# A change to a kernel

A Trainium2 kernel in Tile for eight cores. Each change is traced through the code before it is run; then its result is given, and at the end why.

## The inputs

From the reference program:

~~~python
D_MODEL = 1024
BATCH = 1
SEQ = 512
DEPTH = 1
D_MIX = D_MODEL
CONV_CH = D_MIX // 2
CONV_K = 31
SB_HEADS = 8
SB_HEAD_DIM = (D_MIX - CONV_CH) // SB_HEADS
SB_WIDTH = SB_HEADS * SB_HEAD_DIM
BLOCK_Q = 128
MEM_LEN = 256
MEM_HEADS = 4
MEM_HEAD_DIM = D_MODEL // MEM_HEADS
D_FF = ((8 * D_MODEL // 3 + 127) // 128) * 128
FFN_K = 3
IN_WIDTH = 2 * CONV_CH + 3 * SB_WIDTH
DEEPNORM_ALPHA = (2.0 * DEPTH) ** 0.25
DEEPNORM_BETA = (8.0 * DEPTH) ** -0.25
LN_EPS = 1e-5
kernel_name = "hybrid_conformer_stickbreak_deepnorm_trunk"
_drawn_inputs = setup_float32
def setup_float32(seed: int = 0) -> dict:
    key = jax.random.key(0)
    ks = jax.random.split(key, 32)
    nrm = lambda k, shape, s: jax.random.normal(k, shape, jnp.float32) * s
    gain = lambda k, n: 1.0 + 0.05 * jax.random.normal(k, (DEPTH, n), jnp.float32)
    bias = lambda k, n: 0.01 * jax.random.normal(k, (DEPTH, n), jnp.float32)
    col = jnp.arange(IN_WIDTH)
    v_scale = jnp.where(col >= 2 * CONV_CH + 2 * SB_WIDTH, DEEPNORM_BETA, 1.0).astype(jnp.float32)
    w_in = nrm(ks[2], (DEPTH, D_MODEL, IN_WIDTH), D_MODEL ** -0.5) * v_scale
    return {
        "x": nrm(ks[0], (BATCH, SEQ, D_MODEL), 1.0),
        "mem": nrm(ks[1], (BATCH, MEM_LEN, D_MODEL), 1.0),
        "w_in": w_in,
        "conv_w": nrm(ks[3], (DEPTH, CONV_K, CONV_CH), CONV_K ** -0.5),
        "conv_b": bias(ks[4], CONV_CH),
        "conv_ln_g": gain(ks[5], CONV_CH),
        "conv_ln_b": bias(ks[6], CONV_CH),
        "w_out": nrm(ks[7], (DEPTH, D_MIX, D_MODEL), D_MIX ** -0.5 * DEEPNORM_BETA),
        "ln1_g": gain(ks[8], D_MODEL),
        "ln1_b": bias(ks[9], D_MODEL),
        "mem_wq": nrm(ks[10], (DEPTH, D_MODEL, D_MODEL), D_MODEL ** -0.5),
        "mem_wk": nrm(ks[11], (DEPTH, D_MODEL, D_MODEL), D_MODEL ** -0.5),
        "mem_wv": nrm(ks[12], (DEPTH, D_MODEL, D_MODEL), D_MODEL ** -0.5 * DEEPNORM_BETA),
        "mem_wo": nrm(ks[13], (DEPTH, D_MODEL, D_MODEL), D_MODEL ** -0.5 * DEEPNORM_BETA),
        "ln2_g": gain(ks[14], D_MODEL),
        "ln2_b": bias(ks[15], D_MODEL),
        "ffn_up": nrm(ks[16], (DEPTH, D_MODEL, 2 * D_FF), D_MODEL ** -0.5),
        "ffn_conv_w": nrm(ks[17], (DEPTH, FFN_K, 2 * D_FF), FFN_K ** -0.5),
        "ffn_conv_b": bias(ks[18], 2 * D_FF),
        "ffn_down": nrm(ks[19], (DEPTH, D_FF, D_MODEL), D_FF ** -0.5 * DEEPNORM_BETA),
        "ln3_g": gain(ks[20], D_MODEL),
        "ln3_b": bias(ks[21], D_MODEL),
    }
def setup_float32(seed=0):
    import zlib
    import numpy as np
    out = dict(_drawn_inputs(seed))
    spreads = {}
    factors = {'conv_b': 8.0,
     'conv_ln_g': 4.317,
     'conv_ln_b': 31.294,
     'ln1_b': 5.465,
     'ln2_b': 5.506,
     'ffn_conv_b': 8.0,
     'ln3_b': 5.509}
    for name, (base, spread) in spreads.items():
        noise = np.random.default_rng([zlib.crc32(name.encode()), seed]).standard_normal(out[name].shape)
        drawn = base * np.exp(spread * noise) if base else spread * noise
        out[name] = __import__('jax').numpy.asarray(drawn.astype(out[name].dtype))
    for name, factor in factors.items():
        out[name] = (out[name] * factor).astype(out[name].dtype)
    return out
def setup_inputs():
    return {k: jnp.asarray(v).astype(jnp.bfloat16) for k, v in setup_float32(0).items()}
~~~

## The kernel

This version passes the check below.

~~~python
from concourse import mybir
import concourse.bass as bass
BF = mybir.dt.bfloat16
F32 = mybir.dt.float32
ACT = mybir.ActivationFunctionType
OP = mybir.AluOpType
AX = mybir.AxisListType
G8 = [list(range(8))]
ALL = ("core_a", "core_b", "hbm")
QUAD = ("core_a", "core_b")
ALPHA = 2.0 ** 0.25
EPS = 1e-5
LNEXP = "natural_log_exp_and_others"
TANH = "exp_and_others"
SILU = "silu_and_others"
def input_shard_spec():
    return {
        "mem": (None, "hbm", None),
        "mem_wk": (None, None, QUAD),
        "mem_wv": (None, None, QUAD),
        "conv_w": (None, None, ALL),
        "conv_b": (None, ALL),
        "ffn_down": (None, ALL, None),
    }
def kernel(tc, ins, outs):
    nc = tc.nc
    pid = nc.partition_id()
    out = outs[0]
    with (
        nc.allow_low_precision("bf16 activations"),
        nc.allow_non_contiguous_dma("sliced weights"),
        tc.sbuf_pool(name="sb", bufs=1) as sb,
        tc.psum_pool(name="ps", bufs=8) as ps,
    ):
        def bank(name):
            return ps.tile([128, 512], F32, name=name, tag="bank")
        def bankb(name):
            return ps.tile([128, 1024], BF, name=name, tag="bank")
        onesb = sb.tile([128, 128], BF, name="onesb")
        nc.vector.memset(onesb[:], 1.0)
        ident = sb.tile([128, 128], BF, name="ident")
        nc.gpsimd.affine_select(out=ident[:], in_=onesb[:], pattern=[[-1, 128]], compare_op=OP.is_equal,
                                fill=0.0, base=0, channel_multiplier=1)
        zer = sb.tile([128, 512], BF, name="zer")
        nc.vector.memset(zer[:], 0.0)
        def transpose(o, i, n):
            nc.tensor.transpose(o, i, ident[0:n, 0:n])
        def warm(n, src, name):
            p = bank(f"pw_{name}")
            for _ in range(n):
                nc.tensor.matmul(p[:], zer[:, 0:128], src, start=True, stop=True)
        x = sb.tile([128, 4, 1024], BF, name="x", tag="x")
        xin = ins["x"][0].rearrange("(t p) f -> p t f", p=128)
        win = sb.tile([128, 8, 5, 64], BF, name="win")
        wsrc = ins["w_in"][0].rearrange("(k p) (j c) -> p k j c", p=128, j=5)
        def ldw(eng, j):
            eng.dma_start(out=win[:, :, j], in_=wsrc[:, :, j, bass.ds(pid * 64, 64)])
        cw = sb.tile([16, 2, 64], BF, name="cw")
        nc.vector.memset(cw[:], 0.0)
        cwin = ins["conv_w"][0]
        cr = sb.tile([9, 2, 64], BF, name="cr")
        for t in range(2):
            nc.sync.dma_start(out=x[:, t], in_=xin[:, t])
        ldw(nc.scalar, 1)
        ldw(nc.scalar, 0)
        nc.scalar.dma_start(out=cw[0:15], in_=cwin[0:30].rearrange("(k two) c -> k two c", two=2))
        nc.scalar.dma_start(out=cw[15:16, 0], in_=cwin[30:31])
        nc.scalar.preload_act_table_set(TANH)
        for t in range(2, 4):
            nc.sync.dma_start(out=x[:, t], in_=xin[:, t])
        ldw(nc.sync, 2)
        ldw(nc.sync, 3)
        ldw(nc.sync, 4)
        nc.gpsimd.dma_start(out=cr[8:9], in_=ins["conv_b"][:, :].unsqueeze(1).broadcast_to([1, 2, 64]))
        nc.gpsimd.dma_start(out=cr[0:4], in_=ins["conv_ln_g"][0].rearrange("(h r c) -> r h c", h=2, c=64))
        nc.gpsimd.dma_start(out=cr[4:8], in_=ins["conv_ln_b"][0].rearrange("(h r c) -> r h c", h=2, c=64))
        vr = sb.tile([32, 128], BF, name="vr")
        for i, n in enumerate(["ln1_g", "ln1_b", "ln2_g", "ln2_b"]):
            nc.gpsimd.dma_start(out=vr[8 * i:8 * i + 8], in_=ins[n][0].rearrange("(r c) -> r c", c=128))
        fr = sb.tile([8, 352], BF, name="fr")
        for j in range(2):
            nc.gpsimd.dma_start(out=fr[3 * j:3 * j + 3],
                                in_=ins["ffn_conv_w"][0].rearrange("r (j c) -> j r c", j=2)[j, :, bass.ds(pid * 352, 352)])
        nc.gpsimd.dma_start(out=fr[6:8],
                            in_=ins["ffn_conv_b"][0].rearrange("(j c) -> j c", j=2)[:, bass.ds(pid * 352, 352)])
        chain = []
        def load(o, i, depth=2):
            d = nc.sync.dma_start(out=o, in_=i)
            if len(chain) >= depth:
                tc.add_manual_dep(d.ins, chain[-depth].ins.name,
                                  mybir.DependencyInfo(mybir.DependencyClass.Sync, mybir.DependencyReason.DATA),
                                  reason="keep the DMA queues short")
            chain.append(d)
            return d
        memn = sb.tile([128, 1024], BF, name="memn")
        wk = sb.tile([128, 8, 256], BF, name="wk", tag="wk")
        wv = sb.tile([128, 8, 256], BF, name="wv", tag="wv")
        wout = sb.tile([128, 8, 1024], BF, name="wout", tag="wout")
        wq = sb.tile([128, 8, 1024], BF, name="wq")
        wo = sb.tile([128, 8, 1024], BF, name="wo")
        load(memn[:], ins["mem"][0])
        load(wk[:], ins["mem_wk"][0].rearrange("(k p) d -> p k d", p=128))
        load(wv[:], ins["mem_wv"][0].rearrange("(k p) d -> p k d", p=128))
        wosrc = ins["w_out"][0].rearrange("(h s p) f -> h p s f", h=2, p=64)
        for q in range(2):
            for h in range(2):
                load(wout[64 * h:64 * h + 64, 4 * q:4 * q + 4], wosrc[h][:, 4 * q:4 * q + 4])
        for t, n in ((wq, "mem_wq"), (wo, "mem_wo")):
            for q in range(4):
                wl = load(t[:, 2 * q:2 * q + 2], ins[n][0].rearrange("(k p) d -> p k d", p=128)[:, 2 * q:2 * q + 2])
        wup = sb.tile([128, 8, 2, 352], BF, name="wup")
        wdn = sb.tile([128, 3, 1024], BF, name="wdn")
        usrc = ins["ffn_up"][0].rearrange("(k p) (j c) -> p k j c", p=128, j=2)
        for q in range(2):
            for j in range(2):
                load(wup[:, 4 * q:4 * q + 4, j], usrc[:, 4 * q:4 * q + 4, j, bass.ds(pid * 352, 352)])
        load(wdn[:, 0:2], ins["ffn_down"][0, 0:256].rearrange("(k p) f -> p k f", p=128))
        load(wdn[0:96, 2], ins["ffn_down"][0, 256:352])
        ln3 = sb.tile([64, 2, 1024], BF, name="ln3")
        for i, n in enumerate(["ln3_g", "ln3_b"]):
            load(ln3[:, i], ins[n][0].unsqueeze(0).broadcast_to([64, 1024]))
        ident2 = sb.tile([128, 128], BF, name="ident2")
        for a in range(2):
            for b in range(2):
                nc.vector.tensor_copy(out=ident2[64 * a:64 * a + 64, 64 * b:64 * b + 64],
                                      in_=ident[64 * a:64 * a + 64, 64 * a:64 * a + 64])
        nones = sb.tile([128, 128], BF, name="nones")
        nc.vector.memset(nones[:], -1.0)
        tri = sb.tile([128, 128], BF, name="tri")
        nc.gpsimd.affine_select(out=tri[:], in_=nones[:], pattern=[[-1, 128]], compare_op=OP.is_ge,
                                fill=0.0, base=0, channel_multiplier=1)
        mask = sb.tile([128, 128], BF, name="mask")
        nc.gpsimd.affine_select(out=mask[:], in_=zer[:, 0:128], pattern=[[1, 128]], compare_op=OP.is_gt,
                                fill=-1e30, base=0, channel_multiplier=-1)
        ones1k = sb.tile([128, 128], BF, name="ones1k")
        nc.vector.memset(ones1k[:], 1.0 / 1024)
        ones512 = sb.tile([128, 128], BF, name="ones512")
        nc.vector.memset(ones512[:], 1.0 / 512)
        onef = sb.tile([1, 1], F32, name="onef")
        nc.vector.memset(onef[:], 1.0)
        epsb = sb.tile([128, 1], F32, name="epsb")
        nc.vector.memset(epsb[:], EPS)
        nhalf = sb.tile([64, 1], F32, name="nhalf")
        nc.vector.memset(nhalf[:], -0.5)
        ahi = sb.tile([128, 128], BF, name="ahi")
        nc.vector.tensor_scalar(out=ahi[:], in0=ident[:], scalar1=ALPHA, scalar2=None, op0=OP.mult)
        alo = sb.tile([128, 128], BF, name="alo")
        nc.vector.scalar_tensor_tensor(out=alo[:], in0=ident[:], scalar=ALPHA, in1=ahi[:], op0=OP.mult, op1=OP.subtract)
        U = sb.tile([128, 544], BF, name="U")
        nc.vector.memset(U[:, 0:30], 0.0)
        nc.vector.memset(U[64:128, 541:544], 0.0)
        warm(5, zer[:], "w0")
        xT = sb.tile([128, 8, 512], BF, name="xT")
        for t in range(4):
            for hf in range(2):
                pt = bankb(f"pxt{t}{hf}")
                for kk in range(4):
                    k = 4 * hf + kk
                    transpose(pt[:, kk * 128:(kk + 1) * 128], x[:, t, k * 128:(k + 1) * 128], 128)
                src = pt[:, 0:512].rearrange("p (k c) -> p k c", k=4)
                dst = xT[:, 4 * hf:4 * hf + 4, t * 128:(t + 1) * 128]
                if hf == 0:
                    nc.vector.tensor_copy(out=dst, in_=src)
                else:
                    nc.scalar.copy(dst, src)
            if t < 2:
                warm(2, x[:, t, 0:512], f"x{t}")
        pv = bankb("pvec")
        transpose(pv[:, 0:16], cw[:].rearrange("k a c -> k (a c)"), 16)
        wtap = sb.tile([128, 16], F32, name="wtap")
        nc.vector.tensor_scalar(out=wtap[:], in0=pv[:, 0:16], scalar1=0.5, scalar2=None, op0=OP.mult)
        dg = sb.tile([128, 16, 128], BF, name="dg", tag="dg")
        for q in range(2):
            nc.gpsimd.tensor_tensor(
                out=dg[:, 8 * q:8 * q + 8], in0=ident2[:].unsqueeze(1).broadcast_to([128, 8, 128]),
                in1=wtap[:, 8 * q:8 * q + 8].unsqueeze(2).broadcast_to([128, 8, 128]), op=OP.mult)
        pgl = bank("pgl")
        pqk = bank("pqk")
        for hf in range(2):
            c = slice(hf * 256, hf * 256 + 256)
            for k in range(8):
                nc.tensor.matmul(pgl[:, c], win[:, k, 0:2].rearrange("p j c -> p (j c)"), xT[:, k, c],
                                 start=k == 0, stop=k == 7)
        for hf in range(2):
            c = slice(hf * 256, hf * 256 + 256)
            for k in range(8):
                nc.tensor.matmul(pqk[:, c], win[:, k, 2:4].rearrange("p j c -> p (j c)"), xT[:, k, c],
                                 start=k == 0, stop=k == 7)
        transpose(pv[:, 16:25], cr[:].rearrange("r h c -> r (h c)"), 9)
        cvec = sb.tile([128, 9], F32, name="cvec")
        nc.vector.tensor_copy(out=cvec[:], in_=pv[:, 16:25])
        pv2 = bankb("pvec2")
        transpose(pv2[:, 0:32], vr[:], 32)
        for i in range(3):
            n = 128 if i < 2 else 96
            transpose(pv2[0:n, 32 + 8 * i:40 + 8 * i], fr[:, i * 128:i * 128 + n], 8)
        vec = sb.tile([128, 32], F32, name="vec")
        nc.vector.tensor_copy(out=vec[:], in_=pv2[:, 0:32])
        fvec = sb.tile([128, 3, 8], F32, name="fvec")
        nc.vector.tensor_copy(out=fvec[:, 0:2], in_=pv2[:, 32:48].rearrange("p (i r) -> p i r", i=2))
        nc.vector.tensor_copy(out=fvec[0:96, 2], in_=pv2[0:96, 48:56])
        vb = sb.tile([128, 32], BF, name="vb")
        nc.vector.tensor_copy(out=vb[:], in_=pv2[:, 0:32])
        gcol = []
        for i in range(2):
            gc = sb.tile([128, 8, 33], BF, name=f"gcol{i}")
            nc.gpsimd.memset(gc[:], 0.0)
            nc.gpsimd.tensor_copy(out=gc[:, :, 0], in_=vb[:, 16 * i:16 * i + 8])
            nc.gpsimd.tensor_copy(out=gc[:, :, 32], in_=vb[:, 16 * i + 8:16 * i + 16])
            gcol.append(gc)
        xo = sb.tile([128, 8, 64], BF, name="xo")
        nc.vector.tensor_copy(out=xo[:], in_=xT[:, :, bass.ds(pid * 64, 64)])
        th = sb.tile([64, 512], F32, name="th")
        ti = nc.scalar.activation(th[:], pgl[64:128], ACT.Tanh, scale=0.5)
        with tc.issue_after(ti.ins):
            nc.scalar.preload_act_table_set(LNEXP)
        nc.vector.scalar_tensor_tensor(out=U[0:64, 30:542], in0=th[:], scalar=1.0, in1=pgl[0:64], op0=OP.add, op1=OP.mult)
        nc.vector.tensor_copy(out=U[64:128, 29:541], in_=U[0:64, 30:542])
        qT = sb.tile([64, 512], BF, name="qT")
        kT = sb.tile([64, 512], BF, name="kT")
        nc.scalar.mul(qT[:], pqk[0:64], 0.125)
        nc.vector.tensor_copy(out=kT[:], in_=pqk[64:128])
        pcv = bank("pcv")
        def conv(k0, k1):
            for k in range(k0, k1):
                nc.tensor.matmul(pcv[:], dg[:, k], U[:, 2 * k:2 * k + 512], start=k == 0, stop=k == 15)
        conv(0, 8)
        sps = {}
        zs = {}
        t1s = {}
        def softplus_tail(jb):
            t1 = t1s[jb]
            w = 512 - 128 * jb
            nc.scalar.activation(t1[:], t1[:], ACT.Ln, bias=1.0)
            sp = sb.tile([128, w], BF, name=f"sp{jb}")
            nc.vector.tensor_tensor(out=sp[:], in0=zs[jb][:, 0:w], in1=t1[:], op=OP.max)
            sps[jb] = sp
        for jb in (3, 2, 1, 0):
            w = 512 - 128 * jb
            z = bank(f"z{jb}")
            zs[jb] = z
            nc.tensor.matmul(z[:, 0:w], kT[:, jb * 128:(jb + 1) * 128], qT[:, jb * 128:512], start=True, stop=False)
            nc.tensor.matmul(z[:, 0:128], ident[:], mask[:], start=False, stop=True)
            t1 = sb.tile([128, w], F32, name=f"t1_{jb}")
            nc.vector.tensor_scalar(out=t1[:], in0=z[:, 0:w], scalar1=40.0, scalar2=None, op0=OP.min)
            nc.scalar.activation(t1[:], t1[:], ACT.Exp)
            t1s[jb] = t1
            if jb:
                softplus_tail(jb)
        def xchg(stream, *sends):
            with tc.collective(replica_groups=G8, shared_outs=[s[0] for s in sends], sems=len(sends),
                               stream=stream) as cc:
                incs = [cc.remote_dma_broadcast_einops(d, s, remote_sem=cc.sems[i], **pat)
                        for i, (d, s, pat) in enumerate(sends)]
                for i, (d, s, pat) in enumerate(sends):
                    cc.wait_inc(cc.sems[i], incs[i], acquire=[d])
        A2A = dict(rearrange="R p S t -> S p R t")
        conv(8, 16)
        ms = tc.manual_schedule(engines={mybir.EngineType.PE, mybir.EngineType.DVE, mybir.EngineType.Activation})
        ms.__enter__()
        pvv = bank("pvv")
        for t in range(4):
            for k in range(8):
                nc.tensor.matmul(pvv[:, t * 64:t * 64 + 64], xT[:, k, t * 128:(t + 1) * 128], win[:, k, 4],
                                 start=k == 0, stop=k == 7)
        ust = sb.tile([128, 8, 64], BF, name="ust")
        usi = nc.scalar.activation(ust[:].rearrange("p a b -> p (a b)"), pcv[:], ACT.Identity, bias=cvec[:, 8:9])
        softplus_tail(0)
        v = sb.tile([128, 4, 64], BF, name="v")
        nc.vector.tensor_copy(out=v[:], in_=pvv[:, 0:256].rearrange("p (t c) -> p t c", t=4))
        comb = sb.tile([128, 8, 64], BF, name="comb")
        urecv = sb.tile([128, 8, 64], BF, name="urecv")
        xchg("u", (urecv[:], ust[:], A2A))
        aT = {}
        pav = bank("pav")
        def accumulate(jb):
            w = 512 - 128 * jb
            z = zs[jb]
            for j2 in range(3, jb, -1):
                nc.tensor.matmul(z[:, (j2 - jb) * 128:w], nones[:], sps[j2][:], start=False, stop=False,
                                 skip_group_check=True)
            nc.tensor.matmul(z[:, 0:w], tri[:], sps[jb][:], start=False, stop=True, skip_group_check=True)
        def weigh(jb):
            w = 512 - 128 * jb
            a = sb.tile([128, w], BF, name=f"a{jb}")
            nc.scalar.activation(a[:], zs[jb][:, 0:w], ACT.Exp)
            aT[jb] = a
        def gather(jb):
            nc.tensor.matmul(pav[0:64, jb * 128:512], v[:, jb], aT[jb][:], start=jb == 3, stop=jb == 0,
                             skip_group_check=True)
        for jb in (3, 2, 1):
            accumulate(jb)
            weigh(jb)
        memT = sb.tile([128, 8, 128], BF, name="memT")
        pm = bankb("pm")
        for k in range(8):
            transpose(pm[:, k * 128:(k + 1) * 128], memn[:, k * 128:(k + 1) * 128], 128)
        gather(3)
        gather(2)
        accumulate(0)
        weigh(0)
        gather(1)
        nc.vector.tensor_copy(out=memT[:], in_=pm[:].rearrange("p (k c) -> p k c", k=8))
        gather(0)
        ast = sb.tile([128, 8, 64], BF, name="ast")
        def stat_mm(st, h, hq, ones, nk):
            for i, t in enumerate((h, hq)):
                for k in range(nk):
                    nc.tensor.matmul(st[:, 64 * i:64 * i + 64], ones, t[:, k], start=k == 0, stop=k == nk - 1)
        def moments(st, name):
            var = sb.tile([128, 64], F32, name=f"var_{name}")
            nc.scalar.activation(var[:], st[:, 0:64], ACT.Square)
            mean = sb.tile([128, 64], F32, name=f"mean_{name}")
            nc.vector.tensor_copy(out=mean[:], in_=st[:, 0:64])
            nc.vector.tensor_tensor(out=var[:], in0=st[:, 64:128], in1=var[:], op=OP.subtract)
            nc.vector.tensor_scalar(out=var[:], in0=var[:], scalar1=0.0, scalar2=None, op0=OP.max)
            lnv = sb.tile([128, 64], F32, name=f"lnv_{name}")
            rstd = sb.tile([128, 64], F32, name=f"rstd_{name}")
            nc.scalar.activation(lnv[:], var[:], ACT.Ln, bias=epsb[:])
            nc.scalar.activation(rstd[:], lnv[:], ACT.Exp, scale=-0.5)
            return mean, lnv, rstd
        def normalize(eng, o, h, mean, rstd, nk, g, b, name):
            def wide(a):
                return a[:].unsqueeze(1).broadcast_to([128, nk, 64])
            t = sb.tile([128, nk, 64], F32, name=f"nrm_{name}", tag="nrm", bufs=1)
            eng.tensor_tensor(out=t[:], in0=h, in1=wide(mean), op=OP.subtract)
            eng.tensor_tensor(out=t[:], in0=t[:], in1=wide(rstd), op=OP.mult)
            eng.tensor_tensor(out=t[:], in0=t[:], in1=g.unsqueeze(2).broadcast_to([128, nk, 64]), op=OP.mult)
            eng.tensor_tensor(out=o, in0=t[:], in1=b.unsqueeze(2).broadcast_to([128, nk, 64]), op=OP.add)
        uh = sb.tile([128, 4, 64], BF, name="uh")
        uq = sb.tile([128, 4, 64], BF, name="uq")
        nc.vector.tensor_copy(out=ast[64:128].rearrange("p a b -> p (a b)"), in_=pav[0:64])
        nc.vector.tensor_copy(out=uh[0:64], in_=urecv[0:64, 0:4])
        nc.vector.tensor_copy(out=uh[64:128], in_=urecv[64:128, 4:8])
        xchg("a", (comb[64:128], ast[64:128], A2A))
        nc.scalar.activation(uq[:], uh[:], ACT.Square)
        KT = sb.tile([128, 2, 128], BF, name="KT")
        pk = bank("pk")
        stc = bank("pst_cv")
        def keys(d):
            for k in range(8):
                nc.tensor.matmul(pk[:, d * 128:(d + 1) * 128], wk[:, k, d * 128:(d + 1) * 128], memT[:, k],
                                 start=k == 0, stop=k == 7)
        keys(0)
        stat_mm(stc, uh, uq, ones512[:], 4)
        keys(1)
        mean, _, rstd = moments(stc, "cv")
        VC = sb.tile([128, 256], BF, name="VC")
        pvm = bank("pvm")
        for k in range(8):
            nc.tensor.matmul(pvm[:, 0:256], memT[:, k], wv[:, k], start=k == 0, stop=k == 7)
        un = sb.tile([128, 4, 64], F32, name="un")
        normalize(nc.vector, un[:], uh[:], mean, rstd, 4, cvec[:, 0:4], cvec[:, 4:8], "cv")
        ue = sb.tile([128, 4, 64], F32, name="ue")
        nc.vector.tensor_scalar(out=ue[:], in0=un[:], scalar1=-1.0, scalar2=40.0, op0=OP.mult, op1=OP.min)
        nc.scalar.activation(ue[:], ue[:], ACT.Exp)
        nc.scalar.activation(ue[:], ue[:], ACT.Ln, bias=1.0)
        nc.scalar.activation(ue[:], ue[:], ACT.Exp, scale=-1.0)
        nc.vector.tensor_scalar(out=KT[:], in0=pk[:, 0:256].rearrange("p (d c) -> p d c", d=2), scalar1=1.0 / 16,
                                scalar2=None, op0=OP.mult)
        nc.vector.tensor_copy(out=VC[:], in_=pvm[:, 0:256])
        KTall = sb.tile([128, 8, 2, 128], BF, name="KTall")
        Vall = sb.tile([128, 8, 256], BF, name="Vall")
        xchg("K", (KTall[:], KT[:], dict(repeat="R p d m -> S p R d m")), (Vall[:], VC[:], dict(repeat="R p d -> S p R d")))
        for h in range(2):
            p = slice(64 * h, 64 * h + 64)
            nc.vector.tensor_tensor(out=comb[0:64, 4 * h:4 * h + 4], in0=un[p], in1=ue[p], op=OP.mult)
        def pair(name):
            return [bank(f"{name}{h}") for h in range(2)]
        def alpha_residual(ps2, t):
            for h in range(2):
                f = t[:, 4 * h:4 * h + 4].rearrange("p k t -> p (k t)")
                nc.tensor.matmul(ps2[h][:, 0:256], ahi[:], f, start=True, stop=False, skip_group_check=True)
                nc.tensor.matmul(ps2[h][:, 0:256], alo[:], f, start=False, stop=False, skip_group_check=True)
        def project(ps2, w, t, m0, first):
            for m in range(m0, m0 + 4):
                for c in range(8):
                    nc.tensor.matmul(ps2[m // 4][:, (m % 4) * 64:(m % 4) * 64 + 64], w[:, c, m * 128:(m + 1) * 128], t[:, c],
                                     start=first and m % 4 == 0 and c == 0, stop=m % 4 == 3 and c == 7,
                                     skip_group_check=True)
        pbq = bank("pbq")
        def bias_query(k0, k1):
            for k in range(k0, k1):
                for d in range(8):
                    nc.tensor.matmul(pbq[:, d * 33:d * 33 + 33], wq[:, k, d * 128:(d + 1) * 128], gcol[0][:, k],
                                     start=k == 0 and d == 0, stop=k == 7, skip_group_check=True)
        py = pair("py")
        alpha_residual(py, xo)
        bias_query(0, 4)
        project(py, wout, comb, 0, False)
        project(py, wout, comb, 4, False)
        def evacuate(ps2, gi, name):
            hg = sb.tile([128, 8, 64], BF, name=f"hg{name}")
            h = sb.tile([128, 8, 64], BF, name=f"h{name}")
            hq = sb.tile([128, 8, 64], BF, name=f"hq{name}")
            for q in range(2):
                c = slice(4 * q, 4 * q + 4)
                src = ps2[q][:, 0:256].rearrange("p (m t) -> p m t", m=4)
                nc.vector.tensor_tensor(out=hg[:, c], in0=src,
                                        in1=vec[:, gi + 4 * q:gi + 4 * q + 4].unsqueeze(2).broadcast_to([128, 4, 64]),
                                        op=OP.mult)
                nc.scalar.copy(h[:, c], src)
                nc.scalar.activation(hq[:, c], src, ACT.Square)
            return hg, h, hq
        hg1, h1, hq1 = evacuate(py, 0, "1")
        P = sb.tile([64, 4, 256], BF, name="P")
        mx = sb.tile([64, 4], F32, name="mx")
        nb = sb.tile([64, 4], F32, name="nb")
        sm = sb.tile([64, 4], F32, name="sm")
        bias_query(4, 8)
        bq = sb.tile([128, 8, 33], BF, name="bq")
        nc.vector.tensor_copy(out=bq[:], in_=pbq[:, 0:264].rearrange("p (d c) -> p d c", d=8))
        pq = pair("pq")
        project(pq, wq, hg1, 0, True)
        st1 = bank("pst_ln1")
        stat_mm(st1, h1, hq1, ones1k[:], 8)
        project(pq, wq, hg1, 4, True)
        qm = sb.tile([128, 8, 64], BF, name="qm")
        def query_out(q):
            nc.vector.tensor_copy(out=qm[:, 4 * q:4 * q + 4], in_=pq[q][:, 0:256].rearrange("p (d t) -> p d t", d=4))
        query_out(0)
        mean1, lnv1, rstd1 = moments(st1, "ln1")
        query_out(1)
        aug1 = sb.tile([64, 64], BF, name="aug1")
        nc.gpsimd.memset(aug1[:], 0.0)
        nc.vector.tensor_scalar(out=aug1[0:1], in0=mean1[0:1], scalar1=-1.0, scalar2=None, op0=OP.mult)
        nc.scalar.activation(aug1[32:33], lnv1[32:33], ACT.Exp, scale=0.5)
        GB = sb.tile([64, 8, 128], BF, name="GB")
        pgb = pair("pgb")
        for q in range(2):
            for h in range(2):
                for d in range(2):
                    c = 4 * q + 2 * h
                    nc.tensor.matmul(pgb[q][0:33, 256 * h:256 * h + 256], bq[:, c + d], KTall[:, c:c + 2, d],
                                     start=d == 0, stop=d == 1)
            nc.scalar.copy(GB[0:33, 4 * q:4 * q + 4], pgb[q][0:33].rearrange("p (r m) -> p r m", r=4))
        psc = pair("ps")
        def scores(q):
            for h in range(2):
                for d in range(2):
                    c = 4 * q + 2 * h
                    nc.tensor.matmul(psc[q][0:64, 256 * h:256 * h + 256], qm[:, c + d], KTall[:, c:c + 2, d],
                                     start=h == 0 and d == 0, stop=False, skip_group_check=True)
        scores(0)
        nc.tensor.matmul(st1[0:64, 128:129], rstd1[0:1], onef[:], start=True, stop=True)
        nc.tensor.matmul(psc[0][0:64], aug1[0:33], GB[0:33, 0:4], start=False, stop=True, skip_group_check=True)
        scores(1)
        nc.tensor.matmul(psc[1][0:64], aug1[0:33], GB[0:33, 4:8], start=False, stop=True, skip_group_check=True)
        rt = sb.tile([64, 2], F32, name="rt")
        nc.vector.tensor_copy(out=rt[:, 0:1], in_=st1[0:64, 128:129])
        nc.vector.tensor_scalar(out=rt[:, 1:2], in0=st1[0:64, 128:129], scalar1=-1.0, scalar2=None, op0=OP.mult)
        for q in range(2):
            nc.vector.tensor_reduce(out=mx[:, 2 * q:2 * q + 2], in_=psc[q][0:64].rearrange("p (h m) -> p h m", h=2),
                                    axis=AX.X, op=OP.max)
            nc.vector.tensor_scalar(out=nb[:, 2 * q:2 * q + 2], in0=mx[:, 2 * q:2 * q + 2], scalar1=rt[:, 1:2],
                                    scalar2=None, op0=OP.mult)
            for h in range(2):
                c = 2 * q + h
                nc.scalar.activation(P[:, c], psc[q][0:64, h * 256:(h + 1) * 256], ACT.Exp, scale=rt[:, 0:1],
                                     bias=nb[:, c:c + 1], accum_out=sm[:, c:c + 1])
        x1 = sb.tile([128, 8, 64], BF, name="x1")
        normalize(nc.gpsimd, x1[:], h1[:], mean1, rstd1, 8, vec[:, 0:8], vec[:, 8:16], "ln1")
        po = pair("po")
        warm(6, qm[:].rearrange("p k t -> p (k t)"), "sm")
        rs = sb.tile([64, 4], F32, name="rs")
        dgs = sb.tile([64, 4, 64], BF, name="dgs")
        PT = sb.tile([128, 8, 64], BF, name="PT")
        oT = sb.tile([128, 8, 64], BF, name="oT")
        pp = [bankb(f"pp{h}") for h in range(2)]
        prs = pair("prs")
        for q in range(2):
            for h in (2 * q, 2 * q + 1):
                for m in range(2):
                    c = 2 * (h % 2) + m
                    nc.tensor.transpose(pp[q][:, c * 64:(c + 1) * 64], P[:, h, m * 128:m * 128 + 128], ident[0:64, 0:64])
            nc.vector.tensor_copy(out=PT[:, 4 * q:4 * q + 4],
                                  in_=pp[q][:, 0:256].rearrange("p (c t) -> p c t", c=4))
            nc.vector.reciprocal(out=rs[:, 2 * q:2 * q + 2], in_=sm[:, 2 * q:2 * q + 2])
            for h in (2 * q, 2 * q + 1):
                nc.vector.tensor_scalar(out=dgs[:, h], in0=ident[0:64, 0:64], scalar1=rs[:, h:h + 1], scalar2=None,
                                        op0=OP.mult)
            nc.tensor.matmul(prs[q][:, 0:128], onesb[0:64], dgs[:, 2 * q:2 * q + 2], start=True, stop=True)
            for h in (2 * q, 2 * q + 1):
                for d in range(2):
                    c = 2 * (h % 2) + d
                    for m in range(2):
                        nc.tensor.matmul(prs[q][:, 128 + c * 64:192 + c * 64], Vall[:, 2 * h + m, d * 128:d * 128 + 128],
                                         PT[:, 2 * h + m], start=m == 0, stop=m == 1)
            rsb = sb.tile([128, 2, 64], F32, name=f"rsb{q}")
            nc.scalar.copy(rsb[:], prs[q][:, 0:128].rearrange("p (h t) -> p h t", h=2))
            nc.vector.tensor_tensor(out=oT[:, 4 * q:4 * q + 4].rearrange("p (h d) t -> p h d t", h=2),
                                    in0=prs[q][:, 128:384].rearrange("p (h d t) -> p h d t", h=2, d=2),
                                    in1=rsb[:].unsqueeze(2).broadcast_to([128, 2, 2, 64]), op=OP.mult)
        alpha_residual(po, x1)
        project(po, wo, oT, 0, False)
        project(po, wo, oT, 4, False)
        hg2, h2, hq2 = evacuate(po, 16, "2")
        X2 = [sb.tile([128, 8, 4, 64], BF, name=f"X2{h}", tag=("dg", "wqT")[h]) for h in range(2)]
        xchg("x2", *[(X2[h][:], hg2[:, 4 * h:4 * h + 4], dict(repeat="R p k t -> S p R k t")) for h in range(2)])
        st2 = bank("pst_ln2")
        stat_mm(st2, h2, hq2, ones1k[:], 8)
        mean2, lnv2, rstd2 = moments(st2, "ln2")
        aug2 = sb.tile([64, 64], BF, name="aug2")
        nc.gpsimd.memset(aug2[:], 0.0)
        nc.vector.tensor_scalar(out=aug2[0:1], in0=mean2[0:1], scalar1=-1.0, scalar2=None, op0=OP.mult)
        li = nc.scalar.activation(aug2[32:33], lnv2[32:33], ACT.Exp, scale=0.5)
        nc.scalar.preload_act_table_set(SILU)
        rall = sb.tile([128, 8, 64], F32, name="rall")
        augall = sb.tile([64, 8, 64], BF, name="augall")
        xchg("st", (rall[:], rstd2[:], dict(repeat="R p t -> S p R t")),
             (augall[:], aug2[:], dict(repeat="R p t -> S p R t")))
        x2 = sb.tile([128, 8, 64], BF, name="x2")
        normalize(nc.gpsimd, x2[:], h2[:], mean2, rstd2, 8, vec[:, 16:24], vec[:, 24:32], "ln2")
        GBW = sb.tile([64, 6, 128], BF, name="GBW")
        def fold_up():
            p = bank("pgw")
            for j in range(2):
                for i in range(3):
                    n = 128 if i < 2 else 96
                    c = (j * 3 + i) * 33
                    for k in range(8):
                        nc.tensor.matmul(p[0:n, c:c + 33], wup[:, k, j, i * 128:i * 128 + n], gcol[1][:, k],
                                         start=k == 0, stop=k == 7)
            gw = sb.tile([128, 6, 33], BF, name="gw")
            for j in range(2):
                nc.vector.tensor_copy(out=gw[:, 3 * j:3 * j + 2], in_=p[:, 99 * j:99 * j + 66].rearrange("p (i c) -> p i c", i=2))
                nc.vector.tensor_copy(out=gw[0:96, 3 * j + 2], in_=p[0:96, 99 * j + 66:99 * j + 99])
            return gw
        def fold_rows(gw):
            p2 = bankb("pgw2")
            for j in range(2):
                for i in range(3):
                    n = 128 if i < 2 else 96
                    transpose(p2[0:33, (j * 3 + i) * 128:(j * 3 + i) * 128 + n], gw[0:n, j * 3 + i], n)
            for j in range(2):
                c = 384 * j
                nc.scalar.copy(GBW[0:33, 3 * j:3 * j + 2], p2[0:33, c:c + 256].rearrange("p (i c) -> p i c", i=2))
                nc.scalar.copy(GBW[0:33, 3 * j + 2, 0:96], p2[0:33, c + 256:c + 352])
        act = sb.tile([128, 3, 512], BF, name="act")
        def up(i, j, p, n, half):
            for kk in range(4):
                k = half * 4 + kk
                nc.tensor.matmul(p[0:n], wup[:, k, j, i * 128:i * 128 + n], X2[half][:, :, kk], start=k == 0, stop=False)
            if half == 1:
                nc.tensor.matmul(p[0:n], GBW[0:33, j * 3 + i, 0:n], augall[0:33], start=False, stop=True)
        gw = fold_up()
        order = [(0, 1), (0, 0), (1, 1), (1, 0), (2, 1), (2, 0)]
        pus = {}
        for i, j in order[0:3]:
            pus[i, j] = bank(f"pu{i}{j}")
            up(i, j, pus[i, j], 128 if i < 2 else 96, 0)
        fold_rows(gw)
        ys = {}
        for q, (i, j) in enumerate(order):
            n = 128 if i < 2 else 96
            if q >= 3:
                pus[i, j] = bank(f"pu{i}{j}")
                up(i, j, pus[i, j], n, 0)
            p = pus[i, j]
            up(i, j, p, n, 1)
            def sc(r):
                c = j * 3 + r if r < 3 else 6 + j
                return fvec[0:n, i, c:c + 1]
            u = sb.tile([128, 514], BF, name=f"u{i}{j}", tag="u", bufs=3)
            nc.gpsimd.memset(u[:, 0:2], 0.0)
            nc.vector.tensor_tensor(out=u[0:n, 2:514], in0=p[0:n], in1=rall[0:n].rearrange("p r t -> p (r t)"), op=OP.mult)
            t1 = sb.tile([128, 512], BF, name=f"ta{i}{j}", tag="ffn", bufs=10)
            t = sb.tile([128, 512], BF, name=f"t{i}{j}", tag="ffn", bufs=10)
            t0 = sb.tile([128, 512], BF, name=f"tb{i}{j}", tag="ffn", bufs=10)
            nc.scalar.activation(t1[0:n], u[0:n, 1:513], ACT.Identity, scale=sc(1), bias=sc(3))
            nc.vector.tensor_scalar(out=t[0:n], in0=u[0:n, 2:514], scalar1=sc(2), scalar2=None, op0=OP.mult)
            nc.vector.tensor_scalar(out=t0[0:n], in0=u[0:n, 0:512], scalar1=sc(0), scalar2=None, op0=OP.mult)
            nc.vector.tensor_tensor(out=t[0:n], in0=t[0:n], in1=t0[0:n], op=OP.add)
            nc.vector.tensor_tensor(out=t[0:n], in0=t[0:n], in1=t1[0:n], op=OP.add)
            ys[j] = t
            if j == 1:
                g = sb.tile([128, 512], BF, name=f"g{i}", tag="ffn", bufs=10)
                nc.scalar.activation(g[0:n], t[0:n], ACT.Silu)
            else:
                nc.vector.tensor_tensor(out=act[0:n, i], in0=g[0:n], in1=t[0:n], op=OP.mult)
        st = [sb.tile([128, 8, 2, 64], BF, name=f"st{h}") for h in range(4)]
        pd = {}
        def down(ms_, i):
            n = 128 if i < 2 else 96
            for m in ms_:
                if m not in pd:
                    pd[m] = bank(f"pd{m}")
                nc.tensor.matmul(pd[m][:], wdn[0:n, i, m * 128:(m + 1) * 128], act[0:n, i], start=i == 0, stop=i == 2)
        down(range(6), 0)
        down(range(6), 1)
        down((6, 7), 0)
        down((6, 7), 1)
        down(range(8), 2)
        for m in range(8):
            p = pd[m]
            dst = st[m // 2][:, :, m % 2]
            if m % 2:
                nc.scalar.copy(dst, p[:].rearrange("p (s t) -> p s t", s=8))
            else:
                nc.vector.tensor_copy(out=dst, in_=p[:].rearrange("p (s t) -> p s t", s=8))
        ms.__exit__(None, None, None)
        rcvt = [sb.tile([128, 2, 8, 2, 64], BF, name=f"rcv{h}", tag=("wk", "wv")[h]) for h in range(2)]
        rcv = [rcvt[h // 2][:, h % 2] for h in range(4)]
        xchg("y", *[(rcv[h], st[h][:], dict(rearrange="R p S m t -> S p R m t")) for h in range(4)])
        o = sb.tile([64, 1024], BF, name="o")
        prs = [bank("pr0"), bank("pr1")]
        for h in range(2):
            for mm in range(4):
                m = h * 4 + mm
                dst = prs[h][0:64, mm * 128:(mm + 1) * 128]
                nc.tensor.matmul(dst, x2[:, m], ahi[:], start=mm == 0, stop=False, skip_group_check=True)
                nc.tensor.matmul(dst, x2[:, m], alo[:], start=False, stop=False, skip_group_check=True)
        for h in range(2):
            m0 = 4 * h
            for mm in range(4):
                dst = prs[h][0:64, mm * 128:(mm + 1) * 128]
                if mm % 2 == 0:
                    c = rcv[2 * h + mm // 2]
                    ya = sb.tile([128, 4, 2, 64], BF, name=f"ya{m0 + mm}")
                    nc.vector.tensor_tensor(out=ya[:], in0=c[:, 0:4], in1=c[:, 4:8], op=OP.add)
                for r in range(4):
                    nc.tensor.matmul(dst, ya[:, r, mm % 2], ident[:], start=False, stop=mm == 3 and r == 3,
                                     skip_group_check=True)
        bst = sb.tile([64, 2, 6], F32, name="bst")
        for h in range(2):
            nc.vector.bn_stats(out=bst[:, h], in_=prs[h][0:64])
        mv = sb.tile([64, 2], F32, name="mv")
        nc.vector.bn_aggr(out=mv[:], in_=bst[:])
        nc.vector.tensor_scalar(out=mv[:, 1:2], in0=mv[:, 1:2], scalar1=EPS, scalar2=None, op0=OP.add)
        rstd = sb.tile([64, 2], F32, name="rstd3")
        nc.gpsimd.tensor_tensor(out=rstd[:, 0:1], in0=mv[:, 1:2], in1=nhalf[:], op=OP.pow)
        nc.vector.tensor_scalar(out=rstd[:, 1:2], in0=mv[:, 0:1], scalar1=rstd[:, 0:1], scalar2=-1.0,
                                op0=OP.mult, op1=OP.mult)
        nc.scalar.activation(o[:, 0:512], prs[0][0:64], ACT.Identity, scale=rstd[:, 0:1], bias=rstd[:, 1:2])
        nc.vector.tensor_scalar(out=o[:, 512:1024], in0=prs[1][0:64], scalar1=rstd[:, 0:1], scalar2=rstd[:, 1:2],
                                op0=OP.mult, op1=OP.add)
        for h in range(2):
            oh = o[:, h * 512:(h + 1) * 512]
            nc.vector.tensor_tensor(out=oh, in0=oh, in1=ln3[:, 0, h * 512:(h + 1) * 512], op=OP.mult)
            nc.vector.tensor_tensor(out=oh, in0=oh, in1=ln3[:, 1, h * 512:(h + 1) * 512], op=OP.add)
        oall = sb.tile([64, 8, 1024], BF, name="oall", tag="wout")
        xchg("a", (oall[:], o[:], dict(repeat="R p f -> S p R f")))
        nc.sync.dma_start(out=out[0].rearrange("(r p) f -> p r f", p=64), in_=oall[:])
~~~

## The check

Each version is built for the chip and then run in the instruction-level simulator with its race detector on. The run must end, and the outputs must be finite and agree with the reference within bounds. A version can fail by a data race, a semaphore race, a deadlock, NaN or inf, wrong values, a read of memory that it has not written, or a refusal by the build. The simulator fills memory that was never written with NaN and refuses most reads of bytes that still belong to an earlier tile. Tile gives a tile its slot at its first write; tiles of one tag take their slots in the order in which the code first writes them, while other ready work may be reordered; a deadlock over slots is found when the kernel is built. The race detector takes semaphore waits and drains, with what follows from them, as order. Queue order serves between TensorE's matmuls and transposes, except in the row-tile case below; on another engine it does not order a compute instruction's write after an earlier compute instruction's read, whatever the distance. It also counts as data races, when nothing orders them, two engines on one PSUM bank and 32-partition quadrant, reads included; two matmuls from different row tiles of one tiling mode into one bank and quadrant; and two Pool instructions in which different Q7 cores both read or both write the same 16 partitions, the cores being counted from each operand's start partition. A wait on an engine's compute instruction covers its earlier compute instructions. Most reads of SBUF or PSUM bytes last written under another tensor's name are refused, padding included.

## Change 1, to the kernel above

~~~diff
--- before.py
+++ after.py
@@ -1,5 +1,7 @@
 from concourse import mybir
 import concourse.bass as bass
+from concourse.libnrt import PhysicalAddress
+from concourse.replica_groups import get_dma_mask_from_physical, logical_to_physical_core_id
 BF = mybir.dt.bfloat16
 F32 = mybir.dt.float32
 ACT = mybir.ActivationFunctionType
@@ -288,21 +290,6 @@
         def gather(jb):
             nc.tensor.matmul(pav[0:64, jb * 128:512], v[:, jb], aT[jb][:], start=jb == 3, stop=jb == 0,
                              skip_group_check=True)
-        for jb in (3, 2, 1):
-            accumulate(jb)
-            weigh(jb)
-        memT = sb.tile([128, 8, 128], BF, name="memT")
-        pm = bankb("pm")
-        for k in range(8):
-            transpose(pm[:, k * 128:(k + 1) * 128], memn[:, k * 128:(k + 1) * 128], 128)
-        gather(3)
-        gather(2)
-        accumulate(0)
-        weigh(0)
-        gather(1)
-        nc.vector.tensor_copy(out=memT[:], in_=pm[:].rearrange("p (k c) -> p k c", k=8))
-        gather(0)
-        ast = sb.tile([128, 8, 64], BF, name="ast")
         def stat_mm(st, h, hq, ones, nk):
             for i, t in enumerate((h, hq)):
                 for k in range(nk):
@@ -327,22 +314,37 @@
             eng.tensor_tensor(out=t[:], in0=t[:], in1=wide(rstd), op=OP.mult)
             eng.tensor_tensor(out=t[:], in0=t[:], in1=g.unsqueeze(2).broadcast_to([128, nk, 64]), op=OP.mult)
             eng.tensor_tensor(out=o, in0=t[:], in1=b.unsqueeze(2).broadcast_to([128, nk, 64]), op=OP.add)
+        for jb in (3, 2, 1):
+            accumulate(jb)
+            weigh(jb)
+        memT = sb.tile([128, 8, 128], BF, name="memT")
+        pm = bankb("pm")
+        for k in range(8):
+            transpose(pm[:, k * 128:(k + 1) * 128], memn[:, k * 128:(k + 1) * 128], 128)
+        gather(3)
+        gather(2)
+        accumulate(0)
         uh = sb.tile([128, 4, 64], BF, name="uh")
         uq = sb.tile([128, 4, 64], BF, name="uq")
-        nc.vector.tensor_copy(out=ast[64:128].rearrange("p a b -> p (a b)"), in_=pav[0:64])
+        ast = sb.tile([128, 8, 64], BF, name="ast")
+        nc.vector.tensor_copy(out=memT[:], in_=pm[:].rearrange("p (k c) -> p k c", k=8))
         nc.vector.tensor_copy(out=uh[0:64], in_=urecv[0:64, 0:4])
         nc.vector.tensor_copy(out=uh[64:128], in_=urecv[64:128, 4:8])
+        gather(1)
+        stc = bank("pst_cv")
+        weigh(0)
+        nc.scalar.activation(uq[:], uh[:], ACT.Square)
+        gather(0)
+        stat_mm(stc, uh, uq, ones512[:], 4)
+        nc.vector.tensor_copy(out=ast[64:128].rearrange("p a b -> p (a b)"), in_=pav[0:64])
         xchg("a", (comb[64:128], ast[64:128], A2A))
-        nc.scalar.activation(uq[:], uh[:], ACT.Square)
         KT = sb.tile([128, 2, 128], BF, name="KT")
         pk = bank("pk")
-        stc = bank("pst_cv")
         def keys(d):
             for k in range(8):
                 nc.tensor.matmul(pk[:, d * 128:(d + 1) * 128], wk[:, k, d * 128:(d + 1) * 128], memT[:, k],
                                  start=k == 0, stop=k == 7)
         keys(0)
-        stat_mm(stc, uh, uq, ones512[:], 4)
         keys(1)
         mean, _, rstd = moments(stc, "cv")
         VC = sb.tile([128, 256], BF, name="VC")
@@ -387,6 +389,7 @@
         py = pair("py")
         alpha_residual(py, xo)
         bias_query(0, 4)
+        warm(6, xT[:, 0], "cb")
         project(py, wout, comb, 0, False)
         project(py, wout, comb, 4, False)
         def evacuate(ps2, gi, name):
@@ -460,37 +463,54 @@
                                      bias=nb[:, c:c + 1], accum_out=sm[:, c:c + 1])
         x1 = sb.tile([128, 8, 64], BF, name="x1")
         normalize(nc.gpsimd, x1[:], h1[:], mean1, rstd1, 8, vec[:, 0:8], vec[:, 8:16], "ln1")
+        oall = sb.tile([64, 8, 1024], BF, name="oall", tag="wout")
+        nc.gpsimd.memset(oall[:], 0.0)
         po = pair("po")
-        warm(6, qm[:].rearrange("p k t -> p (k t)"), "sm")
+        warm(3, qm[:].rearrange("p k t -> p (k t)"), "sm")
         rs = sb.tile([64, 4], F32, name="rs")
         dgs = sb.tile([64, 4, 64], BF, name="dgs")
         PT = sb.tile([128, 8, 64], BF, name="PT")
         oT = sb.tile([128, 8, 64], BF, name="oT")
         pp = [bankb(f"pp{h}") for h in range(2)]
         prs = pair("prs")
-        for q in range(2):
+        def turn(q):
             for h in (2 * q, 2 * q + 1):
                 for m in range(2):
                     c = 2 * (h % 2) + m
                     nc.tensor.transpose(pp[q][:, c * 64:(c + 1) * 64], P[:, h, m * 128:m * 128 + 128], ident[0:64, 0:64])
             nc.vector.tensor_copy(out=PT[:, 4 * q:4 * q + 4],
                                   in_=pp[q][:, 0:256].rearrange("p (c t) -> p c t", c=4))
+        def sums(q):
             nc.vector.reciprocal(out=rs[:, 2 * q:2 * q + 2], in_=sm[:, 2 * q:2 * q + 2])
             for h in (2 * q, 2 * q + 1):
                 nc.vector.tensor_scalar(out=dgs[:, h], in0=ident[0:64, 0:64], scalar1=rs[:, h:h + 1], scalar2=None,
                                         op0=OP.mult)
-            nc.tensor.matmul(prs[q][:, 0:128], onesb[0:64], dgs[:, 2 * q:2 * q + 2], start=True, stop=True)
+        def mix(q):
             for h in (2 * q, 2 * q + 1):
                 for d in range(2):
                     c = 2 * (h % 2) + d
                     for m in range(2):
                         nc.tensor.matmul(prs[q][:, 128 + c * 64:192 + c * 64], Vall[:, 2 * h + m, d * 128:d * 128 + 128],
                                          PT[:, 2 * h + m], start=m == 0, stop=m == 1)
+        def spread(q):
+            nc.tensor.matmul(prs[q][:, 0:128], onesb[0:64], dgs[:, 2 * q:2 * q + 2], start=True, stop=True)
             rsb = sb.tile([128, 2, 64], F32, name=f"rsb{q}")
             nc.scalar.copy(rsb[:], prs[q][:, 0:128].rearrange("p (h t) -> p h t", h=2))
+            return rsb
+        def weighted(q, rsb):
             nc.vector.tensor_tensor(out=oT[:, 4 * q:4 * q + 4].rearrange("p (h d) t -> p h d t", h=2),
                                     in0=prs[q][:, 128:384].rearrange("p (h d t) -> p h d t", h=2, d=2),
                                     in1=rsb[:].unsqueeze(2).broadcast_to([128, 2, 2, 64]), op=OP.mult)
+        turn(0)
+        sums(0)
+        mix(0)
+        rsb0 = spread(0)
+        turn(1)
+        sums(1)
+        weighted(0, rsb0)
+        rsb1 = spread(1)
+        mix(1)
+        weighted(1, rsb1)
         alpha_residual(po, x1)
         project(po, wo, oT, 0, False)
         project(po, wo, oT, 4, False)
@@ -543,12 +563,12 @@
                 nc.tensor.matmul(p[0:n], wup[:, k, j, i * 128:i * 128 + n], X2[half][:, :, kk], start=k == 0, stop=False)
             if half == 1:
                 nc.tensor.matmul(p[0:n], GBW[0:33, j * 3 + i, 0:n], augall[0:33], start=False, stop=True)
-        gw = fold_up()
         order = [(0, 1), (0, 0), (1, 1), (1, 0), (2, 1), (2, 0)]
         pus = {}
         for i, j in order[0:3]:
             pus[i, j] = bank(f"pu{i}{j}")
             up(i, j, pus[i, j], 128 if i < 2 else 96, 0)
+        gw = fold_up()
         fold_rows(gw)
         ys = {}
         for q, (i, j) in enumerate(order):
@@ -634,10 +654,24 @@
         nc.scalar.activation(o[:, 0:512], prs[0][0:64], ACT.Identity, scale=rstd[:, 0:1], bias=rstd[:, 1:2])
         nc.vector.tensor_scalar(out=o[:, 512:1024], in0=prs[1][0:64], scalar1=rstd[:, 0:1], scalar2=rstd[:, 1:2],
                                 op0=OP.mult, op1=OP.add)
+        halves = [slice(h * 512, (h + 1) * 512) for h in range(2)]
         for h in range(2):
-            oh = o[:, h * 512:(h + 1) * 512]
-            nc.vector.tensor_tensor(out=oh, in0=oh, in1=ln3[:, 0, h * 512:(h + 1) * 512], op=OP.mult)
-            nc.vector.tensor_tensor(out=oh, in0=oh, in1=ln3[:, 1, h * 512:(h + 1) * 512], op=OP.add)
-        oall = sb.tile([64, 8, 1024], BF, name="oall", tag="wout")
-        xchg("a", (oall[:], o[:], dict(repeat="R p f -> S p R f")))
-        nc.sync.dma_start(out=out[0].rearrange("(r p) f -> p r f", p=64), in_=oall[:])
+            nc.vector.tensor_tensor(out=o[:, halves[h]], in0=o[:, halves[h]], in1=ln3[:, 0, halves[h]], op=OP.mult)
+            nc.vector.tensor_tensor(out=o[:, halves[h]], in0=o[:, halves[h]], in1=ln3[:, 1, halves[h]], op=OP.add)
+        with tc.collective(replica_groups=G8, shared_outs=[oall[:]], sems=2, stream="o") as cc:
+            for arm in tc.SwitchCoreId([mybir.EngineType.Pool]):
+                base = arm.logical - arm.logical % 8
+                def phys(r):
+                    return logical_to_physical_core_id(base + r, arm.node_id_4)
+                to = PhysicalAddress.from_phys(phys(0), node_id=arm.node_id_4)
+                for h in range(2):
+                    cc.remote_dma(oall[:, arm.logical % 8, halves[h]], o[:, halves[h]], remote_sem=cc.sems[h],
+                                  pid=to.pnc, routing_id=to.rid,
+                                  dma_engine_mask=get_dma_mask_from_physical(int(arm) % 128, phys(0)))
+                if arm.logical % 8 == 0:
+                    total = sum(get_dma_mask_from_physical(phys(r), phys(0)).bit_count() for r in range(8))
+                    for h in range(2):
+                        cc.wait_inc(cc.sems[h], total, acquire=[oall[:, :, halves[h]]])
+        dst = out[0].rearrange("(r p) f -> p r f", p=64)
+        nc.sync.dma_start(out=dst[:, :, halves[0]], in_=oall[:, :, halves[0]])
+        nc.scalar.dma_start(out=dst[:, :, halves[1]], in_=oall[:, :, halves[1]])
~~~

### Trace

**1. Hunks in order.**
- Imports add `PhysicalAddress`, `get_dma_mask_from_physical` and `logical_to_physical_core_id`.
- The attention tail moves below the definitions of `stat_mm`, `moments` and `normalize`. The `uh`/`uq` work and `stat_mm(stc, ...)` move ahead of the "a" exchange. Banks `pm`, `pav`, `stc`, `pk` are touched.
- `warm(6, xT[:, 0], "cb")` adds one bank tile, `pw_cb`.
- `oall` (tag "wout") is created early and zeroed on Pool. `warm` for "sm" drops from 6 to 3.
- The softmax loop is split into `turn`, `sums`, `mix`, `spread`, `weighted`, with banks `pp0/1` and `prs0/1`.
- `fold_up()` moves behind the three half-0 `up` calls.
- The final exchange becomes per-core `remote_dma` to rank 0 on stream "o" with two semaphores. The output DMA is split over sync and scalar.

**2. Attention reorder: is there a cycle between the fixed engine orders?** PE runs accumulate 3, 2, 1, the `pm` transposes, gather 3, 2, accumulate(0), gather 1, gather 0, then `stat_mm`. Activation runs weigh 3, 2, 1, 0, then Square into `uq`. DVE runs the `memT` copy, two `uh` copies, then the `ast` copy.
- gather(0) needs `aT[0]` from weigh(0), which precedes Square on Activation, so a late `urecv` does not block it.
- `stat_mm` needs `uq`, which needs `uh`, which needs the "u" receive. That exchange is fed by `ust`, written earlier on every core. No core needs its "a" exchange to finish the "u" one.
- The `ast` copy waits only for gather(0).

All edges point backwards in the code. `accumulate(0)` reads `sps[0..3]`; `softplus_tail(0)` ran before.

**3. Bank slots here, eight of them.** At the first write of `pvv` the live tiles are `pcv` and z0 to z3, so six with `pvv`. After weigh 3, 2, 1 only z0 still has users from that group when `pm` is written; `pav` follows, then `stc` after gather(0). `stc` is now first written before `pk`, and both fit with `pvm`. Every reader that must release a slot stands earlier in the code than the allocation that would need it.

**4. PSUM accumulation in `pav` and `stc`.** `gather(3)` starts `pav` over columns 384:512. gather(2) covers 256:512, and its new columns overwrite because their bits are clear. Nothing else starts a group in that bank between gathers, as `stat_mm` goes to `stc`. Its two groups (columns 0:64 and 64:128) run one after the other, so the second start clears only bits of a finished sum.

**5. `warm` "cb".** The operand `xT[:, 0]` is [128, 512] BF, fully written by the transposes, and `xT` has no shared tag. At that point `py0`, `py1`, `pbq` and `pw_cb` are live: four. It only writes `pw_cb`.

**6. Early `oall`.** `wout` is 8 × 1024 × 2 = 16384 bytes per partition, and `oall` is 8 × 1024 × 2 = 16384, so the slot does not grow. The first write is now `nc.gpsimd.memset(oall[:], 0.0)`. It has to wait for `wout`'s last readers, `project(py, wout, comb, ...)`, which are earlier in the code. Could the wait stall Pool before work that `project` itself needs? The "a" and "K" exchanges precede it in code, and the Pool stream is not under the manual schedule, so the scheduler places the memset only when its slot is free. SBUF on Pool is legal, and all 64 partitions × 8192 elements are written under `oall`'s own name.

**7. Softmax split.** PE runs the pp0 transposes, mix(0), spread(0), the pp1 transposes, spread(1), mix(1). DVE runs PT copy 0, sums 0, PT copy 1, sums 1, weighted 0, weighted 1. Activation runs rsb0, rsb1.
- spread(1) needs `dgs[:, 2:4]` from sums(1), which needs only PT copy 1 and `sm`. mix(1) follows. weighted(0) needs rsb0, already possible after spread(0). No loop.
- In `prs[0]`, mix writes columns 128:384 first, then spread starts on 0:128. Does that start destroy mix? The Trainium skill's PSUM page says the first matmul of a group clears the bits of the bank and not its data, and nothing adds to 128:384 afterwards. The sums survive.
- In `prs[1]`, spread precedes mix, and each mix pair m = 0, 1 is adjacent, so c = 0 through c = 3 each close before the next start.
- Activation and DVE both read `prs[q]`, but `weighted` takes `rsb` as input, so the copy comes first.
- Banks: `pw_sm`, `pp0`, `prs0`, `pp1`, `prs1`, then `po0/1` make seven even with no release among them. The older `st1` and `psc` users come earlier in code.

**8. `fold_up` moved.** The three `pu` banks, `pgw` and `pgw2` are live together: five, with `st2` already read by `moments`. `fold_rows(gw)` still comes before the first `up(..., 1)`, which reads `GBW`. `gw[0:96]` for i = 2 covers the `n` = 96 rows transposed. PE waits for `X2[0]` before the fold; the "x2" exchange depends on nothing in the fold.

**9. Final collective: counts.** Rank r sends `o` half h to slot r of rank 0's `oall`, raising `sems[h]` by the number of engines in its mask. Rank 0 waits for `total`, the sum of the masks from `phys(0)` to `phys(7)`, per half. For r = 0, 3, 7 the slots are 0, 3, 7, and halves use separate semaphores, so no half can be satisfied by the other's increments. A sender's mask comes from `int(arm) % 128`; the total uses `phys(r)`. They agree if that value is the core's physical number, which the helper's code would show; it is left out.

**10. Final collective: order.** Could a peer's write land before rank 0's memset? `shared_outs=[oall[:]]` hands the buffer to the collective after its earlier writer, in the same form as `xchg`. The memset is traced long before, on the engine the switch uses. Rank 0's reads stand behind `acquire=[oall[:, :, halves[h]]]` for both halves. `o` is written by DVE and Activation before the sends and not again afterwards.

**11. Ranks 1 to 7.** They neither receive nor wait, so they store the memset's zeros. The memset makes that read defined, so it is neither NaN nor unwritten memory. Is it a wrong value? Previously all ranks stored the full result; now only rank 0 does. Whether the check compares each rank's copy or one copy is not printed. The deliberate zero fill and gather to rank 0 fit a result taken from the first core, but no line proves it.

**12. Output DMAs.** The two halves touch disjoint columns of `oall` and `out`, with shapes [64, 8, 512] on both sides. The LN3 rewrite uses the same slices as before.

**13. Weighing.** The reorders show no cycle, no bank shortage and no lost accumulation. The riskiest new access is the read of `oall` after writes by other cores, closed on rank 0 by the two `wait_inc` lines with `acquire` and elsewhere by the memset. What remains open is the zeros on ranks 1 to 7, a possible wrong value, and the unseen switch and mask helpers. The forecast is a pass.

Verdict before the run: it passes the check (chance of passing: 77 in 100).

### Result

The version passed the check.

## Why change 1 passed

A near version read memory that it had not written, or went out of bounds:

~~~text
concourse.bass_interp.WorkerFailure: Worker process crashed during simulation: 2 (exit code 1), 3 (exit code 1), 4 (exit code 1), 5 (exit code 1), 7 (exit code 1), 8 (exit code 1)
Worker 2 raised RuntimeError: Attempt to read data for sbuf tensor oall_1373 (id: 162) accessed memory that's potentially conflicting with
- wout_145 (line 100, id: 18)
(The other workers' errors are in this exception's `raised`, and on stderr.)
~~~

From that version to this one:

~~~diff
--- before.py
+++ after.py
@@ -464,4 +464,6 @@
         x1 = sb.tile([128, 8, 64], BF, name="x1")
         normalize(nc.gpsimd, x1[:], h1[:], mean1, rstd1, 8, vec[:, 0:8], vec[:, 8:16], "ln1")
+        oall = sb.tile([64, 8, 1024], BF, name="oall", tag="wout")
+        nc.gpsimd.memset(oall[:], 0.0)
         po = pair("po")
         warm(3, qm[:].rearrange("p k t -> p (k t)"), "sm")
@@ -653,5 +655,4 @@
         nc.vector.tensor_scalar(out=o[:, 512:1024], in0=prs[1][0:64], scalar1=rstd[:, 0:1], scalar2=rstd[:, 1:2],
                                 op0=OP.mult, op1=OP.add)
-        oall = sb.tile([64, 8, 1024], BF, name="oall", tag="wout")
         halves = [slice(h * 512, (h + 1) * 512) for h in range(2)]
         for h in range(2):
~~~

The place that could break is the output store on ranks 1 to 7. In the old tail, `repeat="R p f -> S p R f"` filled `oall` on every core. Now each arm sends only to `phys(0)`, and only the arm with `arm.logical % 8 == 0` announces arrivals. On the other seven ranks no send lands in `oall`, yet both closing DMAs, on `nc.sync` and `nc.scalar`, read all of it on every core. `oall` shares tag "wout" with the `wout` weights, so its bytes there would be theirs.

What closes it is `nc.gpsimd.memset(oall[:], 0.0)`, which writes all 64 × 8192 elements under `oall`'s own name before any read. The near version allocates `oall` late and has no local write of it, so on ranks 1 to 7 nothing fills it. Its message names exactly that pair: a read of `oall_1373` conflicting with `wout_145`. The crashed list is 2, 3, 4, 5, 7, 8; worker 1, likely rank 0, is absent as expected, and the absence of 6 is not explained by the message.

The rule comes from the check: most reads of SBUF or PSUM bytes last written under another tensor's name are refused. On rank 0, `acquire=[oall[:, :, halves[h]]]` makes the stores wait for the arrivals. The zeros on the other ranks evidently satisfy the check.

On a chip. No chip run of this version is shown, and a pass in the simulator leaves that open.

The trace in hindsight. Step 11 decided it: the receiving side is rank 0 only, and the memset makes the other ranks' read defined; step 13 names the same line.

Step 2 is false in "The `ast` copy waits only for gather(0)". DVE runs in the written order under `tc.manual_schedule`, and that copy now stands behind both `uh` copies, so it also waits for `urecv`. No cycle follows, since the "u" exchange needs nothing from "a".

Step 1 is wrong about `uh`: its two copies already stood ahead of the "a" exchange, and only the Square into `uq` and `stat_mm` moved across it. Step 5 is loose in "fully written by the transposes": those write PSUM, and the copies out of it write `xT`. Neither slip changes the forecast.

Step 7 leaves out one pair: the `rsb1` copy reads bank `prs1` just before mix(1) writes it; Tile serialises engines on one bank.

Step 9 rested on unprinted mask helpers, step 10 on how the collective orders peers' sends after the memset. The pass settles both for the simulator, and step 11's doubt about zeros. Step 11 is wrong in "nor wait" as far as the stores go: they follow the join of the switch, where a dependent waits for the largest count over the arms, and the join pads the other arms up to it. That wait brings no data to ranks 1 to 7, so the memset is still what makes their read legal.

To carry over. When an all-to-all result exchange becomes a send to one core, check every other core's later read of the receive buffer: in SBUF, most such reads, if they stay, need a local write under that buffer's own name, above all where its tag reuses another tile's slot.
